# A change to a kernel

A Trainium2 kernel in raw Bass. Each change is traced through the code before it is run; then its result is given, and at the end why.

## The inputs

From the reference program:

~~~python
D_MODEL = 1024
BATCH = 1
SEQ = 512
DEPTH = 2
DEC_BATCH = 8
DEC_SEQ = 8
PAST_LEN = 4096
PAGE_SIZE = 128
HEAD_DIM = 64
H_A = 8
H_B = 8
H_C = D_MODEL // HEAD_DIM
D_A = H_A * HEAD_DIM
D_B = H_B * HEAD_DIM
D_C = H_C * HEAD_DIM
LORA_W = 64
LORA_A = 64
LORA_G = 128
RW_SPLITS = (D_A, 2 * D_A, 3 * D_A, 3 * D_A + LORA_W, 3 * D_A + LORA_W + LORA_A)
RW_COLS = 3 * D_A + LORA_W + LORA_A + LORA_G
FOX_COLS = 3 * D_B + H_B
EVEN_COLS = RW_COLS + FOX_COLS
ODD_COLS = 3 * D_C
D_FF = 4 * D_MODEL
DIL_PAIRS = ((128, 1), (512, 4), (2048, 16))
MAX_WINDOW = max(w for w, _ in DIL_PAIRS)
Q_BLOCK = 128
ROPE_THETA = 10000.0
NORM_EPS = 1e-6
LNX_EPS = 64e-5
ATTN_SCALE = HEAD_DIM ** -0.5
N_EVEN = (DEPTH + 1) // 2
N_ODD = DEPTH // 2
f32 = jnp.float32
kernel_name = "rwkv7_fox_dilated_hybrid_step"
~~~

The reference program's inputs, by name, type and shape:

~~~text
x_prompt: float32 [1, 512, 1024]
x_sample: float32 [8, 8, 1024]
cache_fox_k: float32 [1, 320, 128, 8, 64]
cache_fox_v: float32 [1, 320, 128, 8, 64]
cache_fox_logf: float32 [1, 320, 128, 8]
state_rwkv_wkv: float32 [1, 8, 8, 64, 64]
state_rwkv_shift: float32 [1, 8, 1792]
state_dil_k: float32 [1, 8, 2048, 16, 64]
state_dil_v: float32 [1, 8, 2048, 16, 64]
page_table: int32 [8, 32]
c_prompt: float32 [1, 1024]
c_sample: float32 [8, 1024]
ada_w: float32 [2, 2, 1024, 3072]
ada_b: float32 [2, 2, 3072]
norm_pre: float32 [2, 2, 1024]
norm_post: float32 [2, 2, 1024]
mlp_up: float32 [2, 1024, 4096]
mlp_down: float32 [2, 4096, 1024]
ev_w_in: float32 [1, 1024, 3336]
ev_w_out: float32 [1, 1024, 1024]
rw_mu: float32 [1, 1792]
rw_w0: float32 [1, 512]
rw_w2: float32 [1, 64, 512]
rw_a0: float32 [1, 512]
rw_a2: float32 [1, 64, 512]
rw_g2: float32 [1, 128, 512]
rw_k_k: float32 [1, 512]
rw_k_a: float32 [1, 512]
rw_r_k: float32 [1, 8, 64]
rw_lnx_w: float32 [1, 512]
rw_lnx_b: float32 [1, 512]
fox_b_f: float32 [1, 8]
od_w_in: float32 [1, 1024, 3072]
od_w_out: float32 [1, 1024, 1024]
~~~

## The kernel

This version passes the check below. Parts that the changes do not touch are left out, as marked.

~~~python
from contextlib import ExitStack
import numpy as np
import concourse.bass as bass
from concourse import mybir
P = 128
D = 1024
KC = D // P
NPR = 512
NSEQ, NNEW = 8, 8
NDEC = NSEQ * NNEW
TOK = NPR + NDEC
HALF = TOK // 2
NTILE = NPR // P
HD = 64
DA = 512
RWC, FXC, ODC = 14, 12, 24
# ... lines 17 to 23 left out
NW = 4
BODY = 8
WSCALE = 64.0
# ... lines 27 to 36 left out
def shape_constants():
    i = np.arange(P)
    a, b = i[:, None], i[None, :]
    one = lambda m: m.astype(np.float32)
# ... lines 41 to 86 left out
    odd["cos"] = np.tile(np.cos(ang.astype(np.float64)), (4, 1))
    odd["sin"] = np.tile(np.sin(ang.astype(np.float64)), (4, 1))
# ... lines 89 to 120 left out
    def __init__(self, eng, sem, start=0):
        self.eng, self.sem, self.base, self.n = eng, sem, start, 0
# ... lines 123 to 130 left out
def build_trunk(nc, I, O):
# ... lines 132 to 134 left out
    def sem(name):
        count[0] += 1
        live.append(nc.alloc_semaphore(name=f"{name}_{count[0]}"))
        return live[-1]
    def recycle(mark):
        done = live[mark:]
# ... lines 141 to 143 left out
            def _(pool):
                nc.clear_and_free_semaphores(done)
# ... lines 146 to 151 left out
    def sb(scope, name, shape, dt=F32):
        count[0] += 1
        return scope.enter_context(nc.sbuf_tensor(f"{name}_{count[0]}", shape, dt))
    bank = [top.enter_context(nc.psum_tensor(f"bank{i}", [P, 512], F32)) for i in range(8)]
    flat = lambda t: t[:, :, :].rearrange("p a b -> p (a b)")
    (at_c, _), (at_rw, _), (at_od, _), _ = shape_constants()
    width = lambda at: sum(n for _, n in at.values())
    xT = sb(top, "xT", [P, KC, TOK])
    hT = sb(top, "hT", [P, KC, TOK])
    yT = sb(top, "yT", [P, KC, TOK])
    wring = [sb(top, f"wring{i}", [P, KC, P]) for i in range(NW)]
# ... lines 163 to 184 left out
    w_loaded = [sem(f"w_loaded{i}") for i in range(NW)]
    w_free = sem("w_free")
# ... lines 187 to 193 left out
    segs = [ada[0], (cols_of(I["ev_w_in"][0], RW_COLS), FXC, 1), (cols_of(I["ev_w_in"][0]), RWC, 1), *ada[1:3],
            (cols_of(I["ev_w_out"][0]), 8, 1), (cols_of(I["mlp_up"][0]), 32, 1), (cols_of(I["mlp_down"][0]), 32, 4),
            (cols_of(I["od_w_in"][0]), ODC, 1), ada[3], (cols_of(I["od_w_out"][0]), 8, 1),
            (cols_of(I["mlp_up"][1]), 32, 1), (cols_of(I["mlp_down"][1]), 32, 4)]
# ... lines 198 to 203 stand in the diff
            with eng.Fori(0, loops) as i:
                for s in range(BODY):
                    one(i, lo + s)
            lo += loops * BODY
        for s in range(lo, hi):
            one(0, s)
# ... lines 210 to 216 stand in the diff
                dst = dst.rearrange("p (a b) n -> p a (b n)", a=2)
            eng.dma_start(dst, view(s % parts, i * (BODY // parts) + s // parts)).then_inc(w_loaded[u % NW], 16)
        over_units(eng, lo, hi, one)
    def stream(eng, k):
        load_weights(eng, k, NW, segs[k][1])
# ... lines 222 to 228 stand in the diff
        rows_ok, rows_out, mod_mm, mod_ok = (sem(n) for n in ("rows_ok", "rows_out", "mod_mm", "mod_ok"))
        def group(pe, sub, c):
            g = 6 * subs.index(sub) + c
            pe.wait_ge(rows_out, g + 1)
            for s in range(4 * c, 4 * c + 4):
                unit(pe, sub, s, bank[4 + g % 2])
        def unit(pe, sub, s, out):
            w = wait_weights(pe, ADA[sub], 0, s).rearrange("p (a b) n -> p a (b n)", a=2)
            for g in range(4):
                a, half = g % 2, g // 2
                last = nc.tensor.matmul(out[32 * g:32 * g + 32, 0:256], scT[:, 2 * (s % 4) + a, :], w[:, a, 256 * half:256 * half + 256],
# ... lines 240 to 246 stand in the diff
            g = 6 * i + c
            eng.wait_ge(rows_ok, g + 1)
            if i >= len(modrow) and c == 0:
                eng.wait_ge(mod_mm, i - len(modrow) + 1)
            copy(modrow[i % len(modrow)][:, 2 * P * c:2 * P * c + 2 * P], bank[4 + g % 2][:, 0:2 * P]).then_inc(rows_out, 1)
        def turn_mod(pe, sub):
            i = subs.index(sub)
            pe.wait_ge(rows_out, 6 * i + 6 + 2)
# ... lines 255 to 260 left out
        def finish_mod(dve, sub):
            o, i = 24 * sub, subs.index(sub)
            dve.wait_ge(mod_mm, i + 1)
            for half in range(2):
                for b in range(2):
                    a = o + 2 * half + b
                    nc.vector.tensor_tensor(mod[:, a:o + 24:4, :], bank[6 + i % 2][:, 0:216].rearrange(
                        "p (j b h c) -> p b h j c", b=2, h=2, c=9)[:, b, half],
                        abT[:, a:o + 24:4].unsqueeze(2).to_broadcast([P, 6, 9]), ALU.add).then_inc(mod_ok, 1)
            dve.wait_ge(mod_ok, 6 * i + 4)
            nc.vector.scalar_tensor_tensor(mod[:, o + 8:o + 16, :], mod[:, o + 8:o + 16, :], 1.0,
                                           vec[:, V_PRE + 8 * sub:V_PRE + 8 * sub + 8].unsqueeze(2).to_broadcast([P, 8, 9]),
                                           ALU.add, ALU.mult).then_inc(mod_ok, 1)
# ... lines 274 to 279 left out
    def load_and_turn(decay):
        with ExitStack() as sc:
# ... lines 282 to 287 left out
            cond = conditioning([0], modrow)
# ... lines 289 to 297 left out
            rows = [("rw_mu", V_MU, 14), ("rw_w0", V_W0, 4), ("rw_a0", V_A0, 4), ("rw_k_k", V_KK, 4), ("rw_k_a", V_KA, 4),
# ... lines 299 to 310 left out
            with nc.Block() as block:
                @block.sync
                def _(sp):
                    sp.dma_start(crow[0:1, :], I["c_prompt"]).then_inc(c_in, 16)
                    sp.dma_start(crow[1:9, :], I["c_sample"]).then_inc(c_in, 16)
                    sp.dma_start(cst[:, :], I["cst_common"]).then_inc(cst_in, 16)
                    sp.dma_start(xrow[:, 0:4, :], I["x_prompt"][0].rearrange("(t p) n -> p t n", p=P)).then_inc(x_in, 16)
                    sp.dma_start(xrow[0:NDEC, 4, :], I["x_sample"].rearrange("b t n -> (b t) n")).then_inc(x_in, 16)
                    load_weights(sp, ADA[0], 0, NW)
                    sp.dma_start(pgc[:, :], I["cst_pages"]).then_inc(pg_in, 16)
                    stream(sp, ADA[0])
                @block.tensor
                def _(pe):
# ... lines 324 to 351 left out
                    def turn_pages(g, heads):
# ... lines 353 to 360 left out
                        for h in heads:
                            for b in range(4):
                                rows = slice(32 * b, 32 * b + 32)
# ... lines 364 to 448 left out
                        cond["copy"](dve, nc.vector.tensor_copy, 0, c)
# ... lines 450 to 478 left out
    def split_views(t):
        v = flat(t).bitcast(F16).rearrange("p (m k t) -> p m k t", m=2, t=TOK)
        return v[:, 0], v[:, 1]
# ... lines 482 to 501 left out
    def renorm(sub, add, whole=False, root_known=False):
        high, rest = split_views(yT)
# ... lines 504 to 510 left out
        def on_pe(pe):
            if root_known:
                return
            for k in range(KC):
                pe.wait_ge(squared, k + 1)
                last = ones_sums(pe, bank[6:8], hT[:, k, :], k == 0, k == KC - 1)
            last.then_inc(sum2, 1)
# ... lines 518 to 541 left out
        def on_dve(dve, splits):
# ... lines 543 to 552 left out
            def unit(k):
# ... lines 554 to 575 left out
    def mixed_split():
        high, rest = split_views(hT)
# ... lines 578 to 582 left out
        def on_dve(dve, splits):
            splits()
            for k in range(KC):
                dve.wait_ge(high_ok, k + 1)
                nc.vector.tensor_tensor(rest[:, k, :], yT[:, k, :], high[:, k, :], ALU.subtract).then_inc(rest_ok, 1)
# ... lines 588 to 590 left out
    def project_gated(k, rhs, sub, before=None, sp_last=None):
# ... lines 592 to 594 left out
        def copy_act(act, oc, ps):
            act.wait_ge(acc_ok, oc + 1)
            nc.scalar.activation(sq[:, 0:HALF], ps[:, 0:HALF], ACT.Square, scale=scale).then_inc(sq_a, 1)
            return nc.scalar.mul(yT[:, oc, 0:HALF], ps[:, 0:HALF], mod[:, G + oc, 0:1])
        def copy_dve(dve, oc, ps):
            n = NPR - HALF
            dve.wait_ge(acc_ok, oc + 1)
            nc.vector.tensor_copy(sq[:, HALF:TOK], ps[:, 0:HALF]).then_inc(sq_d, 1)
            dve.wait_ge(sq_d, 2 * oc + 1)
            nc.vector.scalar_tensor_tensor(sq[:, HALF:TOK], sq[:, HALF:TOK], scale * scale, sq[:, HALF:TOK], ALU.mult, ALU.mult).then_inc(sq_d, 1)
            nc.vector.tensor_tensor(dec(yT[:, oc, NPR:TOK]), dec(ps[:, n:HALF]), per_seq(G + oc), ALU.mult).then_inc(smp_d, 1)
            return nc.vector.tensor_scalar(yT[:, oc, HALF:NPR], ps[:, 0:n], mod[:, G + oc, 0:1], None, ALU.mult)
        smp_d = sem("smp_d")
        def on_pool(pool):
            nc.gpsimd.memset(acc[:, :], 0.0).then_inc(acc_ok, 1)
            for oc in range(KC - 1):
# ... lines 611 to 613 left out
                nc.gpsimd.tensor_tensor(acc[:, :], acc[:, :], sq[:, :], ALU.add).then_inc(acc_ok, 1)
# ... lines 615 to 619 left out
            ones_sums(pe, bank[4:6], sq, False, True)
        def after_dve(dve):
            dve.wait_ge(smp_d, KC)
# ... lines 623 to 629 stand in the diff
        between = between or {}
        unit_ok, high_ok, dve_out = sem("unit_ok"), sem("high_ok"), sem("dve_out")
        act_out = act_done or sem("act_out")
        with ExitStack() as sc:
            WH = [sb(sc, f"WH{i}", [P, KC, P], F16) for i in range(2)]
            WL = [sb(sc, f"WL{i}", [P, KC, P], F16) for i in range(2)]
            def with_next(eng, split, evacuate, first, extra, done):
                def one(i, s):
                    split(i, s + 1)
                    evacuate(i, s)
                    if s in extra:
                        extra[s](eng, done)
# ... lines 642 to 650 left out
                if unrolled:
                    for s in range(lo, n - 1):
                        one(0, s)
                else:
                    over_units(eng, lo, n - 1, one)
                evacuate(0, n - 1)
            with nc.Block() as block:
                @block.sync
# ... lines 659 to 671 stand in the diff
                    def chunk(s, c):
                        b = 2 * (s // parts % 2)
                        for m, (w, x) in enumerate(((WH, high), (WH, rest), (WL, high))):
                            for h in range(2):
                                last = nc.tensor.matmul(bank[b + h][:, 0:HALF], w[s % 2][:, c, :],
                                                        x[:, s % parts * KC + c, h * HALF:(h + 1) * HALF],
                                                        start=(s % parts == 0 and c == 0 and m == 0),
                                                        stop=(s % parts == parts - 1 and c == KC - 1 and m == 2))
                        return last
# ... lines 681 to 691 stand in the diff
                        room(0, 1)
                        for c in range(KC):
                            before["ready"](pe, c)
                            for s in range(2):
# ... lines 696 to 702 stand in the diff
                def _(act):
                    act.sem_inc(unit_ok, 2)
                    act.sem_inc(act_out, 2)
                    def split(i, s):
                        w = wait_weights(act, k, i, s)
                        act.wait_ge(unit_ok, i * BODY + (s + 1))
                        nc.scalar.mul(WH[s % 2][:, :, :], w[:, :, :], WSCALE).then_inc(high_ok, 1)
                    def evacuate(i, s):
                        if s % parts < parts - 1:
                            return
                        act.wait_ge(unit_ok, i * BODY + (s + 3))
                        if single:
                            act.wait_ge(act_out, out(i, s) + 2)
                        copy_act(act, out(i, s), bank[2 * (s // parts % 2)]).then_inc(act_out, 1)
                    with_next(act, split, evacuate, before and before["act"], between.get("act", {}), act_out)
                    if after_act:
                        after_act(act)
                @block.vector
# ... lines 721 to 727 stand in the diff
                        if s % parts < parts - 1:
                            return
                        dve.wait_ge(unit_ok, i * BODY + (s + 3))
                        if single:
                            dve.wait_ge(dve_out, out(i, s) + 2)
                        copy_dve(dve, out(i, s), bank[2 * (s // parts % 2) + 1]).then_inc(dve_out, 1)
                    with_next(dve, split, evacuate, before and before["dve"], between.get("dve", {}), dve_out)
# ... lines 735 to 737 left out
                def _(pool):
                    if on_pool:
                        on_pool(pool)
    def project_mixed(k, sub, sp_last=None):
        project_gated(k, split_views(hT), sub, before=mixed_split(), sp_last=sp_last)
    def scaled_copies(dst, scale=1 / WSCALE):
        return (lambda e, oc, ps: nc.scalar.mul(chunk_at(dst, oc, 0, HALF), ps[:, 0:HALF], scale),
                lambda e, oc, ps: nc.vector.tensor_scalar(chunk_at(dst, oc, HALF, TOK), ps[:, 0:HALF], scale, None, ALU.mult))
    def chunk_at(dst, oc, lo, hi):
        return dst[:, ds(oc, 1), lo:hi].rearrange("p a n -> p (a n)")
    def mlp(up, down, sub):
        with ExitStack() as sc:
            uT = sb(sc, "uT", [P, FF // P, TOK])
            high, rest = split_views(uT)
# ... lines 752 to 774 left out
            project_split(up, split_views(yT), act_copy, dve_copy, on_pool=on_pool, act_done=high_a, single=True,
                          before=renorm(sub, True))
            project_gated(down, (high, rest), sub)
    def turn_rows(jobs, extra=None):
        turned, a_out, d_out = sem("row_turned"), sem("row_a"), sem("row_d")
        groups = []
        for src, c0, n, rows in jobs:
# ... lines 782 to 784 left out
        with nc.Block() as block:
            @block.tensor
            def _(pe):
                for g, (src, c0, q, t, rows) in enumerate(groups):
                    if g >= 4:
                        pe.wait_ge(d_out if g % 2 else a_out, (g - 4) // 2 + 1)
                    m = P if t < NTILE else NDEC
                    for j in range(4):
                        last = nc.tensor.transpose(bank[g % 4][0:m, j * P:(j + 1) * P], src[:, c0 + q + j, t * P:t * P + m], ident)
# ... lines 794 to 796 left out
            @block.scalar
            def _(act):
                for g, (src, c0, q, t, rows) in enumerate(groups):
# ... lines 800 to 806 stand in the diff
            def _(dve):
                for g, (src, c0, q, t, rows) in enumerate(groups):
# ... lines 809 to 815 stand in the diff
            def _(sp):
                if extra:
                    extra["sp"](sp, a_out, d_out)
    stored = sem("stored")
    n_stored = [0]
    def store(eng, dst, src):
        n_stored[0] += 1
        eng.dma_start(dst, src).then_inc(stored, 16)
    def all_stored(eng):
        eng.wait_ge(stored, 16 * n_stored[0])
# ... lines 826 to 837 stand in the diff
        rsum, rinv = (sb(scope, n, [P, SR, 2]) for n in ("rsum", "rinv"))
        DG = [t[:, 0:NPR].rearrange("p (t q) -> p t q", q=P) for t in (std, rstd)]
# ... lines 840 to 845 left out
        with nc.Block() as block:
            @block.tensor
            def _(pe):
                def scores(U):
# ... lines 850 to 859 left out
                    for h in range(2 if late_mask is not None else 0):
                        nc.tensor.matmul(scored(U, h)[:, n - P:n], ident, late_mask, start=False, stop=True).then_inc(score_ok, 1)
                def turn(U):
# ... lines 863 to 897 left out
            def _(dve):
                def add_max(U):
# ... lines 900 to 903 left out
                    for h in range(2):
                        dve.wait_ge(score_ok, 2 * U + h + 1)
                        nc.vector.scalar_tensor_tensor(S[U % SR][:, h, 0:n], scored(U, h)[:, 0:n], SCALE, bias_of(2 * pr + h, n),
                                                       ALU.mult, ALU.add).then_inc(add_ok, 1)
# ... lines 908 to 910 left out
                    nc.vector.tensor_reduce(nmx[:, U % SR, :], S[U % SR][:, :, 0:n], AX.X, ALU.max, negate=True).then_inc(max_ok, 1)
                def invert(U):
                    dve.wait_ge(exp_ok, 2 * U + 2)
                    if U >= SR:
# ... lines 915 to 920 stand in the diff
                    nc.vector.tensor_tensor(yT[:, chunk0 + pr, 0:NPR], yT[:, chunk0 + pr, 0:NPR], total[:, :], ALU.mult).then_inc(oc_ok, 1)
                for U in range(NU):
# ... lines 923 to 929 left out
                dve.wait_ge(oc_ok, npairs)
# ... lines 931 to 956 left out
            def _(pool):
                for U in range(NU):
                    pr, qt = divmod(U, 4)
                    pool.wait_ge(inv_ok, U + 1)
                    if qt == 0 and pr:
                        pool.wait_ge(sum_ok, pr)
                    for h in range(2):
                        nc.gpsimd.tensor_scalar(DG[h][:, qt, :], ident, rinv[:, U % SR, h:h + 1], None, ALU.mult).then_inc(dg_ok, 1)
    def attend_past(nt, E, TU, KR, VR, LEAD, chunk0, Q, KNEW, VNEW, load_k, load_v, bias_of, new_bias_of, LANDED=16):
        QB, QH, QL = Q
# ... lines 967 to 983 left out
        with ExitStack() as sc:
# ... lines 985 to 1027 left out
            with nc.Block() as block:
                @block.sync
                def _(sp):
                    for t in range(NT_):
                        if t >= KR:
                            sp.wait_ge(kt_ok, (t - KR + 1) * TU)
                        load_k(sp, t, K[t % KR], k_in[t % KR])
                    for x in range(VR, nt):
                        if x < VR + KR or x in late:
                            take_v(sp, LAST + x)
                @block.gpsimd
                def _(pool):
                    for t in range(NT_):
                        if t % nt == VR - 1:
                            s = t // nt
                            pool.wait_ge(cmx_ok, 2 * s + 2)
                            nc.gpsimd.partition_all_reduce(amx[:, s % 2, :], cmx[:, s % 2, :], P, RMAX).then_inc(amx_ok, 1)
                        x = t - LAST
                        if x < VR or (x >= VR + KR and x not in late):
                            take_v(pool, t)
                @block.tensor
                def _(pe):
                    def turn(n):
# ... lines 1051 to 1150 left out
                def _(dve):
# ... lines 1152 to 1229 left out
                    for vb in range(2 * E):
                        nb = 4 // E
                        for half_ in range(E):
                            for hp in range(2):
                                c, col = chunk0 + 4 * half_, NPR + vb * nb * 8
                                src = bank[vb][64 * hp:64 * hp + 64, :].rearrange("d (b e j r) -> d e j b r", b=nb, e=E, j=4)[:, half_, :, :, 8 * hp:8 * hp + 8]
                                dst = yT[64 * hp:64 * hp + 64, c:c + 4, col:col + nb * 8].rearrange("d j (b q) -> d j b q", b=nb)
                                nc.vector.tensor_copy(dst, src).then_inc(back_out, 1)
                    dve.wait_ge(back_out, 4 * E * E)
    def query_steps(Q, src, halves):
        dst, high, rest = Q
        zero, qb_ok = sem("zero"), sem("qb_ok")
        def on_dve(dve):
# ... lines 1243 to 1245 left out
            for half in range(halves):
                for j in range(4):
                    for hp in range(2):
                        r = slice(64 * hp, 64 * hp + 64)
                        n += 1
                        nc.vector.tensor_scalar(dst[r, half::halves, j, 8 * hp:8 * hp + 8], dec(src[r, 4 * half + j, NPR:TOK]), SCALE, None,
                                                ALU.mult).then_inc(qb_ok, 1)
            dve.wait_ge(qb_ok, n)
            nc.vector.tensor_copy(high[:, :, :, :], dst[:, :, :, :]).then_inc(qb_ok, 1)
            dve.wait_ge(qb_ok, n + 1)
# ... lines 1256 to 1267 stand in the diff
            KNEW = sb(outer, "KNEW", [P, 4, NDEC])
            VNEW = sb(outer, "VNEW", [P, 512])
            nbias = sb(outer, "nbias", [NDEC, NSEQ, 8, 8])
            lfrows = sb(outer, "lfrows", [P, 5, 8])
            with ExitStack() as sc:
                qkvT = sb(sc, "qkvT", [P, FXC, TOK])
                krows = sb(sc, "krows", [P, 5, 512])
                vrows = sb(sc, "vrows", [P, 5, 512])
                lf = std[0:8, :]
                t1, t2 = hT[0:8, 0, :], hT[0:8, 1, :]
                ncum = rstd[0:8, 0:NPR]
                minus = flat(hT)[0:8, 2 * TOK:2 * TOK + 8 * P].rearrange("p (h n) -> p h n", h=8)
                NB = sb(sc, "NB", [P, 8, NPR])
# ... lines 1281 to 1287 stand in the diff
                            last = nc.tensor.matmul(bank[4 + h][0:8, 0:HALF], wf[:, k, :], hT[:, k, h * HALF:(h + 1) * HALF],
                                                    start=(k == 0), stop=(k == KC - 1))
                    last.then_inc(f_mm, 1)
                def f_sum(dve, done):
                    dve.wait_ge(f_mm, 1)
                    for h in range(2):
                        nc.vector.tensor_scalar(lf[:, h * HALF:(h + 1) * HALF], bank[4 + h][0:8, 0:HALF], bf_sb[:, 0:1], None, ALU.add).then_inc(z_ok, 1)
# ... lines 1295 to 1305 left out
                def f_scan(dve, done):
# ... lines 1307 to 1310 left out
                    nc.vector.tensor_tensor_scan(ncum[:, :], C["ones"][0:8, 0:1].to_broadcast([8, NPR]), lf[:, 0:NPR], 0.0, ALU.mult, ALU.add).then_inc(f_d, 1)
                    nc.vector.tensor_scalar(minus[:, :, :], C["sel8"][0:8, :].unsqueeze(2).to_broadcast([8, 8, P]), -1.0, None, ALU.mult).then_inc(f_d, 1)
                def bias_rows(pe, first_head):
                    pe.wait_ge(f_d, 3)
                    if first_head:
                        pe.wait_ge(nb_out, first_head)
                    for h in range(first_head, first_head + 4):
                        nc.tensor.matmul(bank[4 + h % 4][:, :], minus[:, h, :], ncum[:, :], start=True, stop=True).then_inc(nb_mm, 1)
                def bias_out(eng, copy, heads):
                    for h in heads:
                        eng.wait_ge(nb_mm, h + 1)
                        copy(NB[:, h, :], bank[4 + h % 4][:, :]).then_inc(nb_out, 1)
                def take_queries(dve, done):
                    dve.wait_ge(done, 2 + 4)
                    steps(dve)
                def take_keys(dve, done):
                    bias_out(dve, nc.vector.tensor_copy, (1, 3))
# ... lines 1328 to 1334 stand in the diff
                project_split(FOXIN, split_views(yT), *scaled_copies(qkvT), before=first, between=between)
                lt_ok, lt_out, nb_ok, new_c = sem("lt_ok"), sem("lt_out"), sem("nb_ok"), sem("new_c")
                def pe_extra(pe):
                    for t in range(NTILE + 1):
                        m = P if t < NTILE else NDEC
# ... lines 1340 to 1344 left out
                def act_extra(act):
                    nc.scalar.copy(split_views(hT)[0], split_views(yT)[0]).then_inc(moved, 1)
                def dve_extra(dve, a_out):
                    nc.vector.tensor_copy(split_views(hT)[1], split_views(yT)[1]).then_inc(moved, 1)
                    dve.wait_ge(a_out, 3)
                    nc.vector.tensor_copy(VNEW[0:NDEC, :], vrows[0:NDEC, 4, :]).then_inc(new_c, 1)
# ... lines 1351 to 1354 left out
                    nc.vector.tensor_tensor(nbias[:, :, :, :].rearrange("p b h q -> p b h q"),
                                            bank[5][0:NDEC, 0:8].unsqueeze(1).unsqueeze(3).to_broadcast([NDEC, NSEQ, 8, 8]),
                                            C["mask_new"][0:NDEC, :].rearrange("p (b q) -> p b q", b=NSEQ).unsqueeze(2).to_broadcast([NDEC, NSEQ, 8, 8]),
                                            ALU.add).then_inc(new_c, 1)
                def stores(sp, a_out, d_out):
                    sp.wait_ge(a_out, 3)
                    sp.wait_ge(d_out, 2)
                    store_tiles(sp, vrows, O["fox_v_p"], O["fox_v_s"])
                    sp.wait_ge(a_out, 5)
                    sp.wait_ge(d_out, 5)
# ... lines 1365 to 1371 stand in the diff
                    @block.sync
                    def _(sp):
                        all_stored(sp)
            def load_page(cache):
                src = I[cache][0].rearrange("n p h d -> n p (h d)")
                def load(eng, n, dst, done):
                    for a in range(2):
                        page = eng.value_load(pt_sb[0:1, 2 * n + a:2 * n + a + 1], min_val=0, max_val=319)
                        eng.dma_start(dst[a:P:2, :], src[ds(page, 1), :, :].rearrange("a (p e) n -> (a p) (e n)", e=2)).then_inc(done, 16)
                return load
            def bias_of(vs, t0, n):
# ... lines 1383 to 1386 left out
    def rwkv():
        with ExitStack() as sc:
# ... lines 1389 to 1393 left out
            R = {k: rc[:, o:o + n] for k, (o, n) in at_rw.items()}
            S = [sb(sc, f"S{i}", [P, 4, 64]) for i in range(2)]
# ... lines 1396 to 1403 left out
            cond = conditioning([1, 2], [modrow0, later[:, 0:12 * P]])
# ... lines 1405 to 1415 left out
                def _(sp):
                    sp.dma_start(shrow, I["state_rwkv_shift"][0]).then_inc(sh_in, 16)
                    sp.dma_start(rc[:, :], I["cst_rwkv"]).then_inc(rc_in, 16)
                    load_weights(sp, ADA[1], NW, 24)
                    sp.wait_ge(rc_in, 16)
                    sp.wait_ge(l_o, 4)
                    store(sp, O["shift_p"], lst[0:1, :])
                    store(sp, O["shift_s"], lst[1:9, :])
# ... lines 1424 to 1436 left out
                def _(act):
                    act.wait_ge(l_t, 1)
                    for g in range(4):
                        n = 512 if g < 3 else 256
                        nc.scalar.copy(lst[:, g * 512:g * 512 + n], bank[1 + g][0:9, 0:n]).then_inc(l_o, 1)
                    cond["room"](act)
                    for c in range(6):
                        cond["copy"](act, nc.scalar.copy, 1, c)
# ... lines 1445 to 1464 left out
            with nc.Block() as block:
                @block.sync
                def _(sp):
                    load_weights(sp, ADA[2], 0, 8)
                    all_stored(sp)
# ... lines 1470 to 1488 left out
                def _(pe):
                    pe.wait_ge(th, 2)
                    for j, (kind, c) in enumerate(jobs):
# ... lines 1492 to 1494 left out
                        src = (tw, p[64:128, 12, :], tg)[kind]
# ... lines 1496 to 1502 left out
                def _(dve):
                    for c in range(4):
                        nc.vector.tensor_scalar(d[:, 4 + c, :], p[:, 4 + c, :], vec[:, V_KK + c:V_KK + c + 1], None, ALU.mult).then_inc(kk1, 1)
                    dve.wait_ge(kk1, 4)
                    nc.vector.tensor_tensor(e[:, :, 0, :], d[:, 4:8, :], d[:, 4:8, :], ALU.mult).then_inc(kk2, 1)
# ... lines 1508 to 1513 left out
            halves = [(c, h, slice(h * HALF, (h + 1) * HALF)) for c in range(4) for h in range(2)]
# ... lines 1515 to 1517 left out
                def _(sp):
                    load_weights(sp, ADA[2], 8, 24)
                    load_weights(sp, EVOUT, 0, NW)
# ... lines 1521 to 1611 left out
                def _(sp):
                    sp.dma_start(s0v[:, :, :, :], I["state_rwkv_wkv"][0].rearrange("b h v k -> v b h k")).then_inc(s0_in, 16)
# ... lines 1614 to 1917 left out
            with nc.Block() as block:
                @block.sync
                def _(sp):
                    sp.wait_ge(f_d, 4)
                    sp.wait_ge(f_a, 5)
                    store(sp, O["wkv_s"].rearrange("b h v k -> v b h k"), sout.rearrange("p b (h k) -> p b h k", h=8))
                    store(sp, O["wkv_p"].rearrange("h v k -> v h k"), pout.rearrange("p (h k) -> p h k", h=8))
# ... lines 1925 to 2047 left out
                def _(dve):
# ... lines 2049 to 2052 left out
                    def spread(pr, m):
                        src = row[0:NDEC, 0, :] if m == 0 else nU
# ... lines 2055 to 2125 left out
                    for c in range(4):
                        nc.vector.tensor_scalar(y[:, c, new], y[:, c, new], vec[:, V_LW + c:V_LW + c + 1], vec[:, V_LB + c:V_LB + c + 1],
                                                ALU.mult, ALU.add).then_inc(scaled, 1)
                    dve.wait_ge(scaled, 9)
                    nc.vector.tensor_tensor(y[:, :, new], y[:, :, new], bonus[:, :, new], ALU.add).then_inc(plus, 1)
                    dve.wait_ge(plus, 5)
                    nc.vector.tensor_tensor(yT[:, 0:4, new], yT[:, 0:4, new], y[:, :, new], ALU.mult).then_inc(fin, 1)
# ... lines 2133 to 2135 left out
    def dilated():
        with ExitStack() as outer:
            odd_consts = sb(outer, "odd_consts", [P, width(at_od)])
            R = {k: odd_consts[:, o:o + n] for k, (o, n) in at_od.items()}
            QB, QH, QL = [sb(outer, n, [P, 2 * NSEQ, 4, 16], dt) for n, dt in (("QBd", F32), ("QHd", F16), ("QLd", F16))]
            KNEW = sb(outer, "KNEWd", [P, 8, NDEC])
            VNEW = sb(outer, "VNEWd", [P, D])
            oc_in = sem("oc_in")
            def load_consts(sp):
# ... lines 2145 to 2220 stand in the diff
                        all_stored(sp)
            def load_tile(name):
                src = I[name][0].rearrange("b w h d -> b w (h d)")
                early = src.rearrange("b (g r) n -> b g r n", r=16)
                def load(eng, n, dst, done):
                    seq, tile = divmod(n, DILT)
                    if tile < 6:
                        a = early[seq:seq + 1, tile * 16:(tile + 1) * 16, 0:8, :].rearrange("a g r n -> (a g) r n")
                    else:
                        a = src[seq:seq + 1, 1536 + (tile - 6) * P:1536 + (tile - 5) * P, :].rearrange("a w n -> (a w) n")
                    eng.dma_start(dst[:, :], a).then_inc(done, 16)
# ... lines 2232 to 2235 left out
    def add_and_store():
        std1, inv1, scaled, added, turned, row_a, smp_a = (sem(n) for n in ("std1", "inv1", "scaled", "added", "turned", "row_a", "smp_a"))
        with ExitStack() as sc:
            rows = sb(sc, "orows", [P, 5, D])
# ... lines 2240 to 2242 left out
                def _(act):
                    roots(act, bank[4:6], std1)
                    for c in range(KC):
                        act.wait_ge(turned, c + 1)
                        nc.scalar.copy(rows[:, 0:NTILE, c * P:(c + 1) * P], bank[c % 2][:, :].rearrange("p (t n) -> p t n", t=NTILE)).then_inc(row_a, 1)
                        nc.scalar.copy(rows[0:NDEC, NTILE, c * P:(c + 1) * P], bank[2 + c % 2][0:NDEC, 0:P]).then_inc(smp_a, 1)
                @block.vector
                def _(dve):
                    inverse(dve, std1, inv1)
                    add_chunks(dve, scaled, added)
                    dve.wait_ge(added, KC)
# ... lines 2254 to 2264 left out
                def _(sp):
                    for c in range(2, KC + 1, 2):
                        cols = slice((c - 2) * P, c * P)
                        sp.wait_ge(row_a, c)
                        store(sp, out[:, :, cols], rows[:, 0:NTILE, cols])
                        sp.wait_ge(smp_a, c)
                        store(sp, O["y_sample"][:, cols], rows[0:NDEC, NTILE, cols])
                    all_stored(sp)
# ... lines 2273 to 2303 left out
    for name, (_, a) in zip(("cst_common", "cst_rwkv", "cst_odd", "cst_pages"), shape_constants()):
        arrays[f"in_{name}"] = a
        ins[name] = nc.dram_tensor(f"in_{name}", a.shape, F32, kind="ExternalInput").ap()
    for name, shape, _ in _OUTS:
# ... lines 2308 to 2311 left out
~~~

## The check

Each version is built for the chip and then run in the instruction-level simulator with its race detector on. The run must end, and the outputs must be finite and agree with the reference within bounds. A version can fail by a data race, a semaphore race, a deadlock, NaN or inf, wrong values, a read of memory that it has not written, or a refusal by the build. The simulator fills memory that was never written with NaN and refuses most reads of bytes that still belong to an earlier tile.

## Change 1, to the kernel above

~~~diff
--- before.py
+++ after.py
@@ -198,6 +198,12 @@
     ADA, FOXIN, RWIN = (0, 3, 4, 9), 1, 2
     EVOUT, UP0, DOWN0, ODIN, ODOUT, UP1, DOWN1 = 5, 6, 7, 8, 10, 11, 12
     seg_base = [sum(n for _, n, _ in segs[:i]) for i in range(len(segs))]
+    def place(k, s):
+        if k == ODIN and s > 3:
+            return seg_base[ODIN] + 2 * s - 3
+        if k == ADA[3]:
+            return seg_base[ODIN] + min(2 * s + 4, s + 24)
+        return seg_base[k] + s
     def over_units(eng, lo, hi, one):
         loops = (hi - lo) // BODY
         if loops >= 2:
@@ -210,7 +216,7 @@
     def load_weights(eng, k, lo, hi):
         view, _, parts = segs[k]
         def one(i, s):
-            u = seg_base[k] + s
+            u = place(k, s)
             wait_apart(eng, w_free, i * BODY + (u + 1))
             dst = wring[u % NW][:, :, :]
             if k in ADA:
@@ -222,7 +228,7 @@
         if k + 1 < len(segs):
             load_weights(eng, k + 1, 0, NW)
     def wait_weights(pe, k, i, s):
-        u = seg_base[k] + s
+        u = place(k, s)
         pe.wait_ge(w_loaded[u % NW], i * (16 * BODY // NW) + 16 * (u // NW + 1))
         return wring[u % NW]
     def conditioning(subs, modrow):
@@ -240,7 +246,7 @@
                                         start=(s % 4 == 0), stop=(s % 4 == 3), tile_position=(0, 32 * g))
             last.then_inc(w_free, 1)
             if s % 4 == 3:
-                pe.wait_ge(w_free, NW + seg_base[ADA[sub]] + s + 1)
+                pe.wait_ge(w_free, NW + place(ADA[sub], s) + 1)
                 pe.sem_inc(rows_ok, 1)
         def copy_rows(eng, copy, sub, c):
             i = subs.index(sub)
@@ -623,7 +629,7 @@
         project_split(k, rhs, copy_act, copy_dve, after_pe=after_pe, after_dve=after_dve, on_pool=on_pool, before=before, unrolled=True,
                       sp_last=sp_last)
     def project_split(k, rhs, copy_act, copy_dve, after_pe=None, after_act=None, after_dve=None, on_pool=None, on_sp=None, act_done=None, single=False, before=None,
-                      unrolled=False, sp_last=None, between=None):
+                      unrolled=False, sp_last=None, between=None, load=None):
         high, rest = rhs
         _, n, parts = segs[k]
         out = lambda i, s: i * (BODY // parts) + s // parts
@@ -659,13 +665,16 @@
                 def _(sp):
                     if on_sp:
                         on_sp(sp)
-                    stream(sp, k)
+                    if load:
+                        load(sp)
+                    else:
+                        stream(sp, k)
                     if sp_last:
                         sp_last(sp)
                 @block.tensor
                 def _(pe):
                     def room(i, s):
-                        pe.wait_ge(w_free, i * BODY + (NW + seg_base[k] + s + 1))
+                        pe.wait_ge(w_free, i * BODY + (NW + place(k, s) + 1))
                         if s % parts == 0:
                             pe.wait_ge(act_out, out(i, s) + 1)
                             pe.wait_ge(dve_out, out(i, s) + 1)
@@ -681,11 +690,15 @@
                     def one(i, s):
                         room(i, s)
                         for c in range(KC):
+                            if c == KC - 1 and s in pe_within:
+                                if s + 1 < n:
+                                    pe.wait_ge(w_free, NW + place(k, s + 1) + 1)
+                                pe_within[s](pe)
                             last = chunk(s, c)
                         last.then_inc(unit_ok, 1)
                         if s in pe_extra:
-                            pe_extra[s](pe)
-                    pe_extra = between.get("pe", {})
+                            pe_extra[s](pe, act_out, dve_out)
+                    pe_extra, pe_within = between.get("pe", {}), between.get("within", {})
                     if before:
                         before["pe"](pe)
                         room(0, 0)
@@ -696,7 +709,11 @@
                                 last = chunk(s, c)
                                 if c == KC - 1:
                                     last.then_inc(unit_ok, 1)
-                    over_units(pe, 2 if before else 0, n, one)
+                    if unrolled:
+                        for s in range(2 if before else 0, n):
+                            one(0, s)
+                    else:
+                        over_units(pe, 2 if before else 0, n, one)
                     if after_pe:
                         after_pe(pe)
                 @block.scalar
@@ -721,7 +738,7 @@
                 def _(dve):
                     dve.sem_inc(dve_out, 2)
                     def split(i, s):
-                        w = wring[(seg_base[k] + s) % NW]
+                        w = wring[place(k, s) % NW]
                         dve.wait_ge(high_ok, i * BODY + (s + 1))
                         nc.vector.scalar_tensor_tensor(WL[s % 2][:, :, :], w[:, :, :], WSCALE, WH[s % 2][:, :, :], ALU.mult, ALU.subtract).then_inc(w_free, 1)
                     def evacuate(i, s):
@@ -800,7 +817,7 @@
                     if g % 2 == 0:
                         m = P if t < NTILE else NDEC
                         act.wait_ge(turned, g + 1)
-                        nc.scalar.copy(rows[0:m, t, q * P:(q + 4) * P], bank[g % 4][0:m, :]).then_inc(a_out, 1)
+                        nc.scalar.copy(rows(t)[0:m, q * P:(q + 4) * P], bank[g % 4][0:m, :]).then_inc(a_out, 1)
                 if extra:
                     extra["act"](act)
             @block.vector
@@ -809,7 +826,7 @@
                     if g % 2 == 1:
                         m = P if t < NTILE else NDEC
                         dve.wait_ge(turned, g + 1)
-                        nc.vector.tensor_copy(rows[0:m, t, q * P:(q + 4) * P], bank[g % 4][0:m, :]).then_inc(d_out, 1)
+                        nc.vector.tensor_copy(rows(t)[0:m, q * P:(q + 4) * P], bank[g % 4][0:m, :]).then_inc(d_out, 1)
                 if extra:
                     extra["dve"](dve, a_out)
             @block.sync
@@ -826,12 +843,7 @@
     def store_tiles(sp, rows, prompt_out, sample_out):
         store(sp, prompt_out.rearrange("(t p) n -> p t n", p=P), rows[:, 0:NTILE, :])
         store(sp, sample_out, rows[0:NDEC, NTILE, :])
-    def store_rows(rows, prompt_out, sample_out, wait=True):
-        with nc.Block() as block:
-            @block.sync
-            def _(sp):
-                store_tiles(sp, rows, prompt_out, sample_out)
-    def attend_prompt(npairs, qT, kT, vrows, chunk0, bias_of, scope, S, PT, late_mask=None):
+    def attend_prompt(npairs, qT, kT, vrows, chunk0, bias_of, scope, S, PT, late_mask=None, out_room=None):
         NU = 4 * npairs
         SR = len(S)
         nmx = sb(scope, "nmx", [P, SR, 2])
@@ -915,6 +927,8 @@
                         dve.wait_ge(dg_ok, 2 * (U - SR) + 2)
                     nc.vector.reciprocal(rinv[:, U % SR, :], rsum[:, U % SR, :]).then_inc(inv_ok, 1)
                 def out(pr):
+                    if out_room and pr == 0:
+                        out_room(dve)
                     dve.wait_ge(o_ok, pr + 1)
                     nc.vector.tensor_copy(yT[:, chunk0 + pr, 0:NPR], mixed[:, :]).then_inc(scale_ok, 1)
                     dve.wait_ge(scale_ok, pr + 1)
@@ -1256,12 +1270,6 @@
             nc.vector.tensor_tensor(rest[:, :, :, :], dst[:, :, :, :], high[:, :, :, :], ALU.subtract).then_inc(qb_ok, 1)
             dve.wait_ge(qb_ok, n + 2)
         return on_dve
-    def build_queries(Q, src, halves):
-        steps = query_steps(Q, src, halves)
-        with nc.Block() as block:
-            @block.vector
-            def _(dve):
-                steps(dve)
     def fox(decay):
         with ExitStack() as outer:
             QB, QH, QL = [sb(outer, n, [P, NSEQ, 4, 16], dt) for n, dt in (("QB", F32), ("QH", F16), ("QL", F16))]
@@ -1281,7 +1289,7 @@
                 f_mm, z_ok, e_ok, f_d, nb_mm, nb_out, knew = (sem(n) for n in ("f_mm", "z_ok", "e_ok", "f_d", "nb_mm", "nb_out", "knew"))
                 first = renorm(0, False, whole=True, root_known=True)
                 steps = query_steps((QB, QH, QL), qkvT, 1)
-                def f_pe(pe):
+                def f_pe(pe, act_out, dve_out):
                     first["whole"](pe)
                     for k in range(KC):
                         for h in range(2):
@@ -1328,7 +1336,7 @@
                     dve.wait_ge(done, 2 + 8)
                     nc.vector.tensor_copy(KNEW[:, :, :], qkvT[:, 4:8, NPR:TOK]).then_inc(knew, 1)
                     nc.vector.memset(VNEW[NDEC:P, :], 0.0).then_inc(knew, 1)
-                between = {"pe": {4: f_pe, 8: lambda pe: bias_rows(pe, 0), 10: lambda pe: bias_rows(pe, 4)},
+                between = {"pe": {4: f_pe, 8: lambda pe, a, d: bias_rows(pe, 0), 10: lambda pe, a, d: bias_rows(pe, 4)},
                            "act": {5: f_abs, 6: f_exp, 7: f_log, 9: lambda act, done: bias_out(act, nc.scalar.copy, (0, 2)),
                                    10: lambda act, done: bias_out(act, nc.scalar.copy, (4, 6))},
                            "dve": {5: f_sum, 6: take_queries, 7: f_scan, 9: take_keys, 10: lambda dve, done: bias_out(dve, nc.vector.tensor_copy, (5, 7))}}
@@ -1365,7 +1373,7 @@
                     store_tiles(sp, krows, O["fox_k_p"], O["fox_k_s"])
                     sp.wait_ge(lt_out, 2)
                     store_tiles(sp, lfrows, O["fox_logf_p"], O["fox_logf_s"])
-                turn_rows([(qkvT, 8, 4, vrows), (qkvT, 4, 4, krows)], {"pe": pe_extra, "dve": dve_extra, "act": act_extra, "sp": stores})
+                turn_rows([(qkvT, 8, 4, lambda t: vrows[:, t, :]), (qkvT, 4, 4, lambda t: krows[:, t, :])], {"pe": pe_extra, "dve": dve_extra, "act": act_extra, "sp": stores})
                 attend_prompt(4, qkvT[:, 0:4, :], qkvT[:, 4:8, :], vrows, 4, lambda h, n: NB[:, h, 0:n], sc,
                               [sb(sc, f"S{i}", [P, 2, NPR]) for i in range(3)], [sb(sc, f"PT{i}", [P, 2, 13, P]) for i in range(2)], C["causal"])
                 with nc.Block() as block:
@@ -2145,76 +2153,80 @@
                 sp.dma_start(odd_consts[:, :], I["cst_odd"]).then_inc(oc_in, 16)
             with ExitStack() as sc:
                 qkvT = sb(sc, "qkvTd", [P, ODC, TOK])
-                project_split(ODIN, split_views(yT), *scaled_copies(qkvT), on_sp=load_consts, before=renorm(2, True))
-                cond = conditioning([3], [flat(yT)[:, 0:12 * P]])
-                sw_ok, sin_ok, cos_ok, rot = (sem(n) for n in ("sw_ok", "sin_ok", "cos_ok", "rot"))
-                with nc.Block() as block:
-                    @block.sync
-                    def _(sp):
-                        load_weights(sp, ADA[3], NW, 24)
-                        load_weights(sp, ODOUT, 0, NW)
-                    @block.scalar
-                    def _(act):
-                        cond["room"](act)
-                        for c in range(6):
-                            cond["copy"](act, nc.scalar.copy, 3, c)
-                    @block.tensor
-                    def _(pe):
-                        pe.wait_ge(oc_in, 16)
-                        for c in range(16):
-                            if c >= 2:
-                                pe.wait_ge(sin_ok, 2 * (c - 1))
-                            for h in range(2):
-                                last = nc.tensor.matmul(bank[2 * (c % 2) + h][:, 0:HALF], R["swap"], qkvT[:, c, h * HALF:(h + 1) * HALF], start=True, stop=True)
-                            last.then_inc(sw_ok, 1)
-                            if c % 3 == 2:
-                                cond["group"](pe, 3, c // 3)
-                        cond["group"](pe, 3, 5)
-                        cond["turn"](pe, 3)
-                    @block.gpsimd
-                    def _(pool):
-                        pool.wait_ge(oc_in, 16)
-                        for c in range(16):
-                            pool.wait_ge(sw_ok, c + 1)
-                            nc.gpsimd.tensor_tensor(qkvT[:, c, :], qkvT[:, c, :], R["cos"], ALU.mult).then_inc(cos_ok, 1)
-                    @block.vector
-                    def _(dve):
-                        dve.wait_ge(oc_in, 16)
-                        for c in range(16):
-                            dve.wait_ge(sw_ok, c + 1)
-                            t = hT[:, c % 8, :]
-                            if c >= 8:
-                                dve.wait_ge(rot, c - 7)
-                            for h in range(2):
-                                cs_ = slice(h * HALF, (h + 1) * HALF)
-                                nc.vector.tensor_tensor(t[:, cs_], bank[2 * (c % 2) + h][:, 0:HALF], R["sin"][:, cs_], ALU.mult).then_inc(sin_ok, 1)
-                            dve.wait_ge(sin_ok, 2 * c + 2)
-                            dve.wait_ge(cos_ok, c + 1)
-                            nc.vector.tensor_tensor(qkvT[:, c, :], qkvT[:, c, :], t, ALU.add).then_inc(rot, 1)
-                        dve.wait_ge(rot, 16)
-                        cond["finish"](dve, 3)
-                build_queries((QB, QH, QL), qkvT, 2)
+                cond = conditioning([3], [flat(hT)[:, 2 * TOK:2 * TOK + 12 * P]])
+                sw_ok, sin_ok, cos_ok, rot, nw = (sem(n) for n in ("sw_ok", "sin_ok", "cos_ok", "rot", "new_rows"))
+                steps = query_steps((QB, QH, QL), qkvT, 2)
+                def load_both(sp):
+                    rest = sorted([(place(ODIN, s), ODIN, s) for s in range(NW, ODC)] + [(place(ADA[3], s), ADA[3], s) for s in range(24)])
+                    for _, k, s in rest:
+                        load_weights(sp, k, s, s + 1)
+                    load_weights(sp, ODOUT, 0, NW)
+                def modulate(units):
+                    def on_pe(pe):
+                        for s in units:
+                            if s % 4 == 0:
+                                pe.wait_ge(cond["rows_out"], s // 4 + 1)
+                            cond["unit"](pe, 3, s, bank[4 + s // 4 % 2])
+                    return on_pe
+                def swap(c):
+                    def on_pe(pe, act_out, dve_out):
+                        if c == 0:
+                            pe.wait_ge(oc_in, 16)
+                        else:
+                            pe.wait_ge(sin_ok, 2 * c)
+                        pe.wait_ge(act_out, 2 + c + 1)
+                        pe.wait_ge(dve_out, 2 + c + 1)
+                        for h in range(2):
+                            last = nc.tensor.matmul(bank[6 + h][:, 0:HALF], R["swap"], qkvT[:, c, h * HALF:(h + 1) * HALF], start=True, stop=True)
+                        last.then_inc(sw_ok, 1)
+                    return on_pe
+                def rotate(c):
+                    def on_dve(dve, done):
+                        dve.wait_ge(sw_ok, c + 1)
+                        t = hT[:, c % 2, :]
+                        if c >= 2:
+                            dve.wait_ge(rot, c - 1)
+                        for h in range(2):
+                            cs_ = slice(h * HALF, (h + 1) * HALF)
+                            nc.vector.tensor_tensor(t[:, cs_], bank[6 + h][:, 0:HALF], R["sin"][:, cs_], ALU.mult).then_inc(sin_ok, 1)
+                        nc.vector.tensor_tensor(qkvT[:, c, :], qkvT[:, c, :], R["cos"], ALU.mult).then_inc(cos_ok, 1)
+                        dve.wait_ge(sin_ok, 2 * c + 2)
+                        dve.wait_ge(cos_ok, c + 1)
+                        nc.vector.tensor_tensor(qkvT[:, c, :], qkvT[:, c, :], t, ALU.add).then_inc(rot, 1)
+                    return on_dve
+                def take_queries(dve, done):
+                    dve.wait_ge(rot, 16)
+                    steps(dve)
+                def take_keys(dve, done):
+                    nc.vector.tensor_copy(KNEW[:, :, :], qkvT[:, 8:16, NPR:TOK]).then_inc(nw, 1)
+                    nc.vector.memset(VNEW[NDEC:P, :], 0.0).then_inc(nw, 1)
+                def take_group(c):
+                    return lambda act, done: cond["copy"](act, nc.scalar.copy, 3, c)
+                def last_group(act):
+                    cond["copy"](act, nc.scalar.copy, 3, 5)
+                between = {"pe": {c + 2: swap(c) for c in range(16)},
+                           "within": {**{s + 2: modulate([s]) for s in range(21)}, ODC - 1: modulate([21, 22, 23])},
+                           "act": {2: lambda act, done: cond["room"](act), **{4 * c + 5: take_group(c) for c in range(5)}},
+                           "dve": {**{c + 3: rotate(c) for c in range(16)}, 19: take_queries, 20: take_keys}}
+                project_split(ODIN, split_views(yT), *scaled_copies(qkvT), on_sp=load_consts, before=renorm(2, True), unrolled=True,
+                              between=between, load=load_both, after_act=last_group)
                 vrows = sb(sc, "vrowsd", [P, 5, D])
-                turn_rows([(qkvT, 8, 8, vrows)])
-                store_rows(vrows, O["dil_k_p"], O["dil_k_s"])
-                with nc.Block() as block:
-                    @block.sync
-                    def _(sp):
-                        all_stored(sp)
-                turn_rows([(qkvT, 16, 8, vrows)])
-                store_rows(vrows, O["dil_v_p"], O["dil_v_s"])
-                nw = sem("new_rows")
-                with nc.Block() as block:
-                    @block.vector
-                    def _(dve):
-                        nc.vector.tensor_copy(KNEW[:, :, :], qkvT[:, 8:16, NPR:TOK]).then_inc(nw, 1)
-                        nc.vector.memset(VNEW[NDEC:P, :], 0.0).then_inc(nw, 1)
-                        nc.vector.tensor_copy(VNEW[0:NDEC, :], vrows[0:NDEC, 4, :]).then_inc(nw, 1)
-                        dve.wait_ge(nw, 3)
+                krows = flat(yT)[:, 0:4 * D].rearrange("p (t n) -> p t n", t=4)
+                def stores(sp, a_out, d_out):
+                    sp.wait_ge(a_out, 5)
+                    sp.wait_ge(d_out, 5)
+                    store(sp, O["dil_v_p"].rearrange("(t p) n -> p t n", p=P), vrows[:, 0:NTILE, :])
+                    store(sp, O["dil_v_s"], VNEW[0:NDEC, :])
+                    sp.wait_ge(a_out, 10)
+                    sp.wait_ge(d_out, 10)
+                    store(sp, O["dil_k_p"].rearrange("(t p) n -> p t n", p=P), krows)
+                    store(sp, O["dil_k_s"], vrows[0:NDEC, NTILE, :])
+                turn_rows([(qkvT, 16, 8, lambda t: vrows[:, t, :] if t < NTILE else VNEW), (qkvT, 8, 8, lambda t: krows[:, t, :] if t < NTILE else vrows[:, t, :])],
+                          {"pe": lambda pe: cond["turn"](pe, 3), "act": lambda act: None, "dve": lambda dve, a_out: cond["finish"](dve, 3), "sp": stores})
                 spare = flat(hT)
                 S = [spare[:, 3584:4608].rearrange("p (h n) -> p h n", h=2)] + [sb(sc, f"Sd{i}", [P, 2, NPR]) for i in range(2)]
                 PT = [spare[:, 0:26 * P].rearrange("p (h t q) -> p h t q", h=2, t=13), sb(sc, "PTd", [P, 2, 13, P])]
-                attend_prompt(8, qkvT[:, 0:8, :], qkvT[:, 8:16, :], vrows, 0, lambda h, n: R["lc_prompt"][:, NPR - n:NPR], sc, S, PT)
+                attend_prompt(8, qkvT[:, 0:8, :], qkvT[:, 8:16, :], vrows, 0, lambda h, n: R["lc_prompt"][:, NPR - n:NPR], sc, S, PT, out_room=all_stored)
                 with nc.Block() as block:
                     @block.sync
                     def _(sp):
~~~

### Trace

1. Hunks in order.
 - `place(k, s)`: interleaves ODIN and ADA[3] ring positions. It is used by `load_weights`, `wait_weights`, the `rows_ok` wait, PE `room` and DVE `split`.
 - `project_split`: gains `load`; PE gains `within` extras before chunk 7 of a unit; PE extras take `act_out, dve_out`; PE unrolls when `unrolled`.
 - `turn_rows`: `rows` becomes a function of t. `store_rows` and `build_queries` are removed.
 - `attend_prompt`: `out_room` on DVE before the first write of yT.
 - fox: signatures only.
 - dilated: swap (banks 6, 7), rotation, ADA[3] units (banks 4, 5), queries and KNEW move into the ODIN projection; modrow sits in hT; krows in yT; V sample rows in VNEW.

2. Is `place` a permutation? Segment lengths give bases of 170 for ODIN, 194 for ADA[3] and 218 for ODOUT, taking each ada as 24 units. ODIN 0..3 gives 170..173; s=4 gives 175; s=5 gives 177; s=23 gives 213. ADA[3] s=0 gives 174, s=1 gives 176, s=19 gives 212, s=20 gives 214, and 21, 22, 23 give 215, 216, 217. Every position 170..217 appears once. The sorted list in `load_both` issues 174, 175, ..., 217, then ODOUT 218..221. DOWN0's `stream` already loaded ODIN 0..3, so nothing is loaded twice or missed.

3. Do w_free increments arrive in ring order, although DVE and PE both make them? For a up to 20, ADA unit a (place 174+2a) runs inside PE unit a+2, after `pe.wait_ge(w_free, NW + place(k, s + 1) + 1)`. First trip, PE unit 2: the wait is for 4+173+1 = 178, so split 3 is done; ADA 0 makes 179. Split 4 waits through `high_ok` for ACT's split 4, which waits `unit_ok` >= 5, signalled by unit 2's last matmul. That matmul is issued after ADA 0's, and the TensorEngine page of the Trainium skill says matmuls complete in program order. So 180 comes after 179. Middle trip, PE unit 10: wait 4+189+1 = 194, ADA 8 (place 190) makes 195, split 12 (191) makes 196. Last trips: PE unit 22 waits 218, ADA 20 makes 219; unit 23 adds 220, 221, 222 from PE alone. The count order holds.

4. Does the `rows_ok` wait meet only its own increment? After ADA 3 (place 180) the wait is for 185. Split 7 (place 181) needs unit 5 complete, and ADA 3 runs inside unit 5, so DVE cannot supply that count. After ADA 23 the wait is 222, again PE's own. Closed.

5. Do the row banks receive their first credit? `modulate([0])` is `within[2]`. For s=0 it executes `pe.wait_ge(cond["rows_out"], s // 4 + 1)`, that is rows_out >= 1, before chunk 7 of ODIN unit 2. `conditioning([3], ...)` makes a new rows_out semaphore. The visible incrementer is the copy in `copy_rows`, which first waits `rows_ok` >= 1, and that follows ADA unit 3 in PE unit 5. So the first value must come from elsewhere. `turn_mod` waits for `6 * i + 6 + 2`, six copies plus two, and the bank reuse pattern g+1 over two banks also asks for two starting credits. ACT in rwkv calls `cond["room"](act)` before its copies. The body of room is left out, but these counts make it the source of the two credits.

6. When does ACT reach room here? `"act": {2: lambda act, done: cond["room"](act), ...}`. In `with_next`, `one` runs `split(i, s + 1)`, then `evacuate(i, s)`, and only then `extra[s]`. For s=2, split 3 waits `unit_ok` >= 4, met after units 0 and 1. Then `evacuate` has parts 1, so it does not return early, and runs `act.wait_ge(unit_ok, i * BODY + (s + 3))` = 5.

7. Who brings unit_ok to 5? ACT adds 2 at the start; the `before` path increments once each for units 0 and 1, giving 4. The next increment is `last.then_inc(unit_ok, 1)` in `one(0, 2)`, attached to chunk 7 of unit 2. `pe_within[s](pe)` stands ahead of that chunk at `c == KC - 1`. PE therefore stands at rows_out >= 1 with chunk 7 unissued, unit_ok stays 4, ACT stands in evacuate(2), and room is behind it. Could the omitted lines 642-650 move this? They concern the start of the walk (splits 0 and 1, the `before` work). Key 2 is consulted in the printed `one`, after the printed evacuate. Moving the start does not put room ahead of evacuate(2).

8. Is any other engine able to release it? DVE performs split 3 and then waits the same unit_ok >= 5 in its evacuate(2). SP loads as far as w_free allows: with w_free at 178 it loads up to place 177 and waits. Neither touches rows_out. The cycle PE to ACT to PE has no exit.

9. The copy placements, for comparison: `take_group(c)` at key 4c+5 follows evacuate(4c+5), and ADA 4c+3 runs inside that same PE unit, with no PE wait on that copy before ADA 4(c+2) in PE unit 4c+10. Those placements are live; only the initial credit is behind its own consumer.

10. Remaining places. swap(c) after unit c+2 waits act_out and dve_out >= c+3, meaning chunk c is evacuated; its banks 6 and 7 are protected by `sin_ok` >= 2c. rotate(c) at DVE key c+3 is preceded by PE extra c+2, so it terminates. DVE's rotation uses hT 0..1151 and modrow uses 1152..2687, disjoint. PE unrolling keeps unit order.

11. Last block. krows takes 4096 of yT's 4608 columns after the projection has ended. `out_room=all_stored` makes DVE wait for the stores before the first yT write. VNEW rows 0..63 come from `turn_rows` t=4, rows 64..127 from the memset in take_keys. PT reuses modrow's bytes in a later block, after the turn. No second fault shows; the keys "unit" and "rows_out" of the conditioning result lie in left-out lines.

12. Weighing. The ring order, banks and late storage close. The one fault found occurs on every schedule: PE waits for rows_out in unit 2, and the credit is issued by ACT only after unit 2 completes. It rests on room being the initial rows_out credit, which the +2 in turn and the group waits support. The forecast is that the run stops in the ODIN projection with PE, ACT, DVE and SP all waiting.

Verdict before the run: it deadlocks (chance of passing: 8 in 100).

### Result

The version deadlocked.

~~~text
DeadlockException: Deadlock detected!
simulate(): machine quiescent with 12 timeline(s) still parked — deadlock:
  Core 0: PE waits for ACT, ACT waits for PE.
  The program has branches, so an instruction said to be still to come may never run.
  Core 0: PE is stuck at I-27712 (EventSemaphore, just before kernel.py:245): rows_out_378 (Sem109) is 0 and must be >= 1. ACT I-29087 (EventSemaphore, just before kernel.py:726) would add 2, but comes 1 instruction after I-29086, where ACT is stuck; 6 more instructions would add to it.
  Core 0: ACT is stuck at I-29086 (Activation, kernel.py:761): unit_ok_403 (Sem134) is 4 and must be >= 5. PE I-27722 (Matmult, kernel.py:685) would add 1, but comes 10 instructions after I-27712, where PE is stuck; 21 more instructions would add to it.
  Core 0: DVE is stuck at I-29284 (TensorScalarPtr
~~~

## Trying a fix

Steps 5 to 8 found this: PE's rows_out_378 wait (0, needs 1) precedes the matmul that raises unit_ok_403 from 4 to 5; ACT's add of 2 stands behind that 5. PE should issue the credit itself, independent of left-out loop bounds. DVE's line is cut.

~~~diff
--- before.py
+++ after.py
@@ -2165,4 +2165,6 @@
                     def on_pe(pe):
                         for s in units:
+                            if s == 0:
+                                cond["room"](pe)
                             if s % 4 == 0:
                                 pe.wait_ge(cond["rows_out"], s // 4 + 1)
@@ -2207,5 +2209,5 @@
                 between = {"pe": {c + 2: swap(c) for c in range(16)},
                            "within": {**{s + 2: modulate([s]) for s in range(21)}, ODC - 1: modulate([21, 22, 23])},
-                           "act": {2: lambda act, done: cond["room"](act), **{4 * c + 5: take_group(c) for c in range(5)}},
+                           "act": {4 * c + 5: take_group(c) for c in range(5)},
                            "dve": {**{c + 3: rotate(c) for c in range(16)}, 19: take_queries, 20: take_keys}}
                 project_split(ODIN, split_views(yT), *scaled_copies(qkvT), on_sp=load_consts, before=renorm(2, True), unrolled=True,
~~~

PE now adds 2 to rows_out before its waits for 1 and 2. ACT's copies follow rows_ok, so their increments come later and the final count stays 8. The risk is that the left-out room body is likely, but not visibly, engine-neutral. A storage or semaphore race in the moved rotation, turning or late stores may also have been hidden, though the printed orders close. Chance of passing: 77 in 100.

The patched version passed the check.

The pass confirms that PE can give the two `rows_out` credits. It does not test each hunk alone, and the patched version was not run on a chip. The patch cures the cycle and gives up no overlap. PE's first two `rows_out` waits now count its own credit, so banks 4 and 5 rest there on other waits, which the race detector accepted. That room's body suits any engine was a guess at left-out lines.

## Why change 1 failed

The rule comes from the code: a credit must not stand behind a wait that its consumer can satisfy only after it has spent that credit. In `with_next`, `evacuate(i, s)` precedes `extra[s]`, so a credit at ACT's key 2 needs the very unit in which PE spends it.

In the earlier kernel the conditioning had its own block. ACT called room first there, with no evacuation ahead of it.

A chip would hang too (not run): each queue waits on a semaphore that only the other can raise, an unsatisfiable set of waits as the Trainium skill's page on debugging hangs describes.

The trace in hindsight. The forecast was right, and by the real cause. Steps 5 to 7 decided it, and they hold. Step 5 inferred from the `+ 2` in turn that the left-out room gives two initial credits; the message confirms an ACT instruction that "would add 2". Step 7's doubt about the left-out start of `with_next` is settled too: ACT sits one instruction before that credit. The six further adders to rows_out match the six copies, and the 21 further adders to unit_ok match units 3 to 23. The closures in steps 3, 4 and 9 to 11 agree with the patched version passing in the simulator, though no run tested them singly.

To carry over. When work with a credit semaphore is moved into hooks of a pipelined loop, check for each credit that it does not come after a wait, on its own engine or reached through another, that the consumer can satisfy only after it has spent that credit. Include the waits of the loop's own evacuation where the hooks run after it.
